# A change to a kernel

A Trainium2 kernel in raw Bass. Each change is traced through the code before it is run; then its result is given, and at the end why.

## The inputs

From the reference program:

~~~python
D_MODEL = 1024
BATCH = 1
SEQ = 512
DEPTH = 1
DEC_BATCH = 8
DEC_SEQ = 4
PAST_LEN = 4096
PAGE_SIZE = 128
S5_WIDTH = D_MODEL // 2
S5_GROUP = 16
S5_GROUPS = S5_WIDTH // S5_GROUP
S5_STATE = 64
RET_HEADS = 4
RET_DK = D_MODEL // 8
RET_DV = D_MODEL // 8
RET_WIDTH = RET_HEADS * RET_DV
RET_CHUNK = 128
MIX_WIDTH = S5_WIDTH + RET_WIDTH
IN_WIDTH = S5_WIDTH + RET_HEADS * (2 * RET_DK + 2 * RET_DV)
IN_SPLITS = (S5_WIDTH,
             S5_WIDTH + RET_HEADS * RET_DK,
             S5_WIDTH + 2 * RET_HEADS * RET_DK,
             S5_WIDTH + 2 * RET_HEADS * RET_DK + RET_WIDTH)
D_FF = ((8 * D_MODEL // 3 + 255) // 256) * 256
N_MOD = 9
ROPE_BASE = 10000.0
EPS = 1e-6
kernel_name = 'hymba_s5_retnet_macaron_adaln_step'
~~~

The reference program's inputs, by name, type and shape:

~~~text
x_prompt: float32 [1, 512, 1024]
x_sample: float32 [8, 4, 1024]
state_ssm_re: float32 [1, 8, 32, 64]
state_ssm_im: float32 [1, 8, 32, 64]
state_ret: float32 [1, 8, 4, 128, 128]
c_prompt: float32 [1, 1024]
c_sample: float32 [8, 1024]
w_ada: float32 [1, 1024, 9216]
b_ada: float32 [1, 9216]
norm_ffn1: float32 [1, 1024]
ffn1_w_in: float32 [1, 1024, 5632]
ffn1_w_out: float32 [1, 2816, 1024]
norm_mix: float32 [1, 1024]
w_in_mix: float32 [1, 1024, 2560]
s5_lambda_re: float32 [1, 32, 64]
s5_lambda_im: float32 [1, 32, 64]
s5_log_dt: float32 [1, 32]
s5_b_re: float32 [1, 32, 64, 16]
s5_b_im: float32 [1, 32, 64, 16]
s5_c_re: float32 [1, 32, 16, 64]
s5_c_im: float32 [1, 32, 16, 64]
s5_d: float32 [1, 512]
s5_w_glu: float32 [1, 512, 1024]
w_out_mix: float32 [1, 1024, 1024]
norm_ffn2: float32 [1, 1024]
ffn2_w_in: float32 [1, 1024, 5632]
ffn2_w_out: float32 [1, 2816, 1024]
w_ada_final: float32 [1024, 2048]
b_ada_final: float32 [2048]
norm_final: float32 [1024]
~~~

## The kernel

This version passes the check below. Parts that the changes do not touch are left out, as marked.

~~~python
from contextlib import ExitStack, contextmanager
import numpy as np
import concourse.bass as bass
from concourse import mybir
F32, F32R = mybir.dt.float32, mybir.dt.float32r
ALU, ACT = mybir.AluOpType, mybir.ActivationFunctionType
P = 128
D_MODEL, SEQ, DEC_BATCH, DEC_SEQ, PAST_LEN = 1024, 512, 8, 4, 4096
D_FF = ((8 * D_MODEL // 3 + 255) // 256) * 256
EPS = 1e-6
DT = D_MODEL // P
HALVES = 2
HP, HS = SEQ // 2, DEC_BATCH * DEC_SEQ // 2
HALF = HP + HS
NS = DEC_BATCH * DEC_SEQ
TOK = SEQ + NS
NC_ = 1 + DEC_BATCH
FT = D_FF // P
HT = FT // 2
KMAX = HT
HEADS, DK, DV = 4, P, P
CT, NT, SEG = 4, 16, 128
ADA_BLOCKS, ADA_UNITS, ADA_N = 22, 4, 512
MOD_TILES = ADA_BLOCKS * 4
SH1, SC1, G1, SH2, SC2, G2, SH3, SC3, G3, SHF, SCF = range(0, MOD_TILES, DT)
UP = [(0, HT, DT), (15, HT, DT), (48, HT, DT), (63, HT, DT)]
DOWN = [(11, 4, HT), (26, 4, HT), (59, 4, HT), (74, 4, HT)]
PROJ_U, PROJ_REST, GLU, OUT = (30, 2, DT), (32, 8, DT), (40, 4, 4), (44, 4, DT)
# ... lines 29 to 52 left out
class Steps:
    def __init__(self, eng, sem):
        self.eng, self.sem, self.base, self.k = eng, sem, 0, 0
    def mark(self, ins):
        ins.then_inc(self.sem, 1)
        self.k += 1
    def wait(self):
        self.eng.wait_ge(self.sem, self.base + self.k)
    def step(self, ins):
        self.mark(ins)
        self.wait()
    @contextmanager
    def loop(self, start, end, per):
        before = self.base + self.k
        with self.eng.Fori(start, end) as i:
            self.base, self.k = (i - start) * per + before, 0
            yield i
            assert self.k == per, (self.k, per)
        self.base, self.k = before + (end - start) * per, 0
def build(nc, a):
    with ExitStack() as ctx:
        def sb(name, shape, dt=F32):
            return ctx.enter_context(nc.sbuf_tensor(name, shape, dt))
        sems = {}
        def sem(name):
            if name not in sems:
                sems[name] = ctx.enter_context(nc.semaphore(name))
            return sems[name]
        x = sb("x", [P, DT, HALVES, HALF])
        h_hi = sb("h_hi", [P, DT, HALVES, HALF], F32R)
        h_lo = sb("h_lo", [P, DT, HALVES, HALF], F32R)
# ... lines 84 to 86 left out
        mod = sb("mod", [P, MOD_TILES, NC_])
# ... lines 88 to 93 left out
        hs32 = root[:].rearrange("p h n -> p (h n)")[:, 0:DT * NS].rearrange("p (t h n) -> p t h n", t=DT, h=HALVES)
        gs = [sb(f"gs{s}", [P, HALVES, HS]) for s in range(2)]
        tmp = [sb(f"tmp{s}", [P, HALVES, HALF]) for s in range(2)]
        h32 = [sb(f"h32_{s}", [P, HALVES, HALF]) for s in range(2)]
# ... lines 98 to 114 left out
        proj = sb("proj", [P, 20, TOK])
        bus = sb("bus", [P, 2, NT, NS])
        norm_tmp, norm_out = (proj[:, n:n + DT].rearrange("p t (h c) -> p t h c", h=HALVES) for n in (DT, 0))
# ... lines 118 to 120 left out
        with ExitStack() as late:
            def lsb(name, shape):
                return late.enter_context(nc.sbuf_tensor(name, shape, F32))
# ... lines 124 to 132 left out
        with ExitStack() as life:
            def rsb(name, shape):
                return life.enter_context(nc.sbuf_tensor(name, shape, F32))
            bu = [rsb(f"bu{s}", [P, 2, 4, SEG]) for s in range(2)]
# ... lines 137 to 140 left out
            swap = rsb("swap", [P, TOK])
        with ExitStack() as life:
            def rsb(name, shape):
                return life.enter_context(nc.sbuf_tensor(name, shape, F32))
            ks = rsb("ks", [P, TOK])
            vt, kt = rsb("vt", [P, 5, DV]), rsb("kt", [P, 5, DK])
            sc = rsb("sc", [P, 10 * P])
# ... lines 148 to 156 left out
        rope = [t[:].rearrange("p h n -> p (h n)") for t in (sumsq, root)]
        vs = rope[0]
        acc = [ctx.enter_context(nc.psum_tensor(f"acc{s}", [P, 2, 512], F32)) for s in range(2)]
        pn = ctx.enter_context(nc.psum_tensor("pn", [P, 2, 512], F32))
# ... lines 161 to 168 left out
        def prompt(t):
            return t[:, :, 0:HP]
        def sample(t):
            return t[:, :, HP:HALF]
# ... lines 173 to 184 left out
        raw_in = [sem(f"raw_in{s}") for s in range(2)]
        hi_ready = [sem(f"hi_ready{s}") for s in range(2)]
        lo_ready = [sem(f"lo_ready{s}") for s in range(2)]
        acc_ready = [sem(f"acc_ready{s}") for s in range(2)]
        acc_free = [sem(f"acc_free{s}") for s in range(2)]
        ada_in = [sem(f"ada_in{u}") for u in range(ADA_UNITS)]
        ada_hi_ready, ada_lo_ready, ada_used = sem("ada_hi_ready"), sem("ada_lo_ready"), sem("ada_used")
        ada_row_ready, ada_turned, mod_ready = sem("ada_row_ready"), sem("ada_turned"), sem("mod_ready")
        prm_in, x_in, b_in, c_in = sem("prm_in"), sem("x_in"), sem("b_in"), sem("c_in")
# ... lines 194 to 199 stand in the diff
        h_lo_ready = [sem("h_lo_even"), sem("h_lo_odd")]
        hs_ready, hs_hi_ready, hs_lo_ready, scaled = sem("hs_ready"), sem("hs_hi_ready"), sem("hs_lo_ready"), sem("scaled")
        hid_hi_ready, hid_lo_ready = sem("hid_hi_ready"), sem("hid_lo_ready")
        y_even, y_odd = sem("y_even"), sem("y_odd")
        stored = sem("stored")
        act_step, dve_step, pool_step = sem("act_step"), sem("dve_step"), sem("pool_step")
        s5_angle, s5_exp, s5_trig, bbar_ready, bbar_turned, lb_ready = (sem(n) for n in (
            "s5_angle", "s5_exp", "s5_trig", "bbar_ready", "bbar_turned", "lb_ready"))
        staged, b_done, bs_done = sem("staged"), sem("b_done"), sem("bs_done")
        bu_ready, bus_ready, y_used = sem("bu_ready"), sem("bus_ready"), sem("y_used")
        bu_used, xi_ready, y_ready = sem("bu_used"), sem("xi_ready"), sem("y_ready")
        z_ready, xr_ready, x_last_ready, lbs_clear = (sem(n) for n in ("z_ready", "xr_ready", "x_last_ready", "lbs_clear"))
        xs_ready, xs_last_ready, ys_ready, y_all = (sem(n) for n in ("xs_ready", "xs_last_ready", "ys_ready", "y_all"))
        gelu_ready, g_hi_ready, g_lo_ready, m_hi_ready, m_lo_ready = (sem(n) for n in (
            "gelu_ready", "g_hi_ready", "g_lo_ready", "m_hi_ready", "m_lo_ready"))
        lcs_staged, krot_ready, qrot_ready, qsw_ready, ksw_ready = (sem(n) for n in (
            "lcs_staged", "krot_ready", "qrot_ready", "qsw_ready", "ksw_ready"))
        m32_ready, r_lo_ready = sem("m32_ready"), sem("r_lo_ready")
# ... lines 218 to 222 left out
        tk_ready, scores_ready, spp_ready, sp_ready, sn_ready, ot_ready, head_stored = (sem(n) for n in (
            "tk_ready", "scores_ready", "spp_ready", "sp_ready", "sn_ready", "ot_ready", "head_stored"))
        eps_ready, table_done, pool_settled, dve_settled = (sem(n) for n in (
# ... lines 226 to 228 left out
        def _(sp):
# ... lines 230 to 335 left out
            sp.wait_ge(head_stored, 16 * 2 * HEADS + 16)
        @block.gpsimd
        def _(pool):
            st = Steps(pool, pool_step)
            def tt(out, in0, in1, op, moving=False):
                if moving:
                    pool.sem_inc(pool_settled, 1)
                return pool.tensor_tensor(out, in0, in1, op)
            def split_lo(pair, s, k):
                pool.wait_ge(hi_ready[s], pair + 1)
                tt(w_lo[s][:, 0:k], w_raw[s][:, 0:k], w_hi[s][:, 0:k].bitcast(F32), ALU.subtract).then_inc(lo_ready[s], 1)
            def split_pairs(phase, start=0):
                first, n, k = phase
                with pool.Fori(start, n) as i:
# ... lines 350 to 357 stand in the diff
                        .then_inc(h_lo_ready[0], 1)
            def normed_phase(j, phase):
                split_lo(phase[0], 0, phase[2])
# ... lines 361 to 368 left out
            pool.sem_inc(sumsq_ready, 1)
# ... lines 370 to 374 left out
            pool.sem_inc(xi_ready, 2)
            def segment(ct, j):
                gi, b = 4 * ct + j, j % 2
                er, ei = et[:, 0, bass.ds(4 * ct, 4), :], et[:, 1, bass.ds(4 * ct, 4), :]
                pa_, pb_ = view4(h32[0]), view4(h32[1])
                pool.wait_ge(z_ready, gi + 1)
                pool.wait_ge(y_ready, gi + 1)
                pool.wait_ge(xi_ready, gi + 2)
# ... lines 383 to 400 stand in the diff
                pool.wait_ge(xi_ready, 4 * ct + 4 + 2)
# ... lines 402 to 408 stand in the diff
            pool.sem_inc(r_lo_ready, 1)
            st.step(pool.memset(epsm[:, :, 0:1], EPS))
            st.step(pool.memset(epsm[:, :, 1:2], -0.5))
            pool.wait_ge(hsm_in, 16)
            def spread_v(h):
                pool.wait_ge(kt_ready, h + 1)
                if not (isinstance(h, int) and h == 0):
# ... lines 416 to 422 stand in the diff
                if not last:
# ... lines 424 to 439 stand in the diff
            split_pairs(DOWN[2])
            split_pairs(UP[3])
            split_pairs(DOWN[3])
        @block.scalar
        def _(act):
            st = Steps(act, act_step)
            def copy(out, in_, scale=1.0):
                return nc.scalar.activation(out, in_, ACT.Copy, scale=scale)
            def split_hi(pair, s, k, first_use=False):
                act.wait_ge(raw_in[s], 16 * pair + 16)
                if not first_use:
                    act.wait_ge(acc_ready[s], pair)
                copy(w_hi[s][:, 0:k], w_raw[s][:, 0:k]).then_inc(hi_ready[s], 1)
            def ada_split(b, u):
                act.wait_ge(ada_in[u], 16 * b + 16)
                if not (isinstance(b, int) and b == 0 and u < 2):
                    act.wait_ge(ada_used, 4 * b + (u - 1))
                copy(ada_hi[u % 2][:], ada_raw[u][:]).then_inc(ada_hi_ready, 1)
            def ada_read(b):
                act.wait_ge(ada_used, 4 * b + 4)
                if not (isinstance(b, int) and b == 0):
                    act.wait_ge(ada_turned, b)
                copy(ada_row, pa[0:2 * NC_, :]).then_inc(ada_row_ready, 1)
# ... lines 463 to 466 left out
            copy(c_split[:, :, 0:NC_], act_c.rearrange("p (t n) -> p t n", n=NC_)).then_inc(c_hi_ready, 1)
# ... lines 468 to 471 left out
            for u in range(2, 4):
                ada_split(0, u)
            ada_read(0)
            act.wait_ge(s5_angle, 1)
# ... lines 476 to 499 stand in the diff
                    if i == 0:
                        act.wait_ge(hs_ready, j + 1)
                        copy(h_hi[:, :, :, HP:HALF], hs32).then_inc(hs_hi_ready, 1)
                    act.wait_ge(tile_ready[1], done)
                    copy(prompt(h_hi[:, odd]), prompt(norm_out[:, odd])).then_inc(h_hi_ready[1], 1)
            def up(phase, block0, normed=False):
                first = phase[0]
                def hidden(f, ada, first_use=False, k_next=DT, split=False):
# ... lines 508 to 514 left out
                    act.wait_ge(acc_ready[0], pair + 1)
                    if not first_use:
                        act.wait_ge(acc_free[1], pair)
# ... lines 518 to 522 left out
                    act.wait_ge(acc_free[1], pair + 1)
                    copy(hid_hi[:, f], h32[0][:]).then_inc(hid_hi_ready, 1)
# ... lines 525 to 534 left out
            def splits(phase, start=0):
                first, n, k = phase
                with act.Fori(start, n - 1) as i:
                    split_hi(i + first, 1, k)
                    split_hi(i + (first + 1), 0, k)
# ... lines 540 to 548 stand in the diff
            st.step(nc.scalar.activation(lc[:, :, 1, :], lc[:, :, 1, :], ACT.Copy, scale=-1.0))
            splits(DOWN[0])
            act.wait_ge(bbar_turned, 1)
            copy(lb[:], pn[:].rearrange("p r (t n) -> p t r n", t=CT)).then_inc(lb_ready, 1)
# ... lines 553 to 558 left out
            def mixer_order(t):
                return (t[:, 0:SEQ].rearrange("p (h n) -> p h n", h=2), t[:, SEQ:TOK].rearrange("p (h n) -> p h n", h=2))
            def read_proj(pair, s, m, func=ACT.Copy):
                act.wait_ge(acc_ready[s], pair + 1)
                out_p, out_s = mixer_order(proj[:, m])
                nc.scalar.activation(out_p, prompt(acc[s]), func)
                return nc.scalar.activation(out_s, sample(acc[s]), func)
# ... lines 566 to 572 left out
            for i in range(PROJ_U[1]):
# ... lines 574 to 576 left out
                read_proj(pair, 0, 2 * i).then_inc(acc_free[0], 1)
                split_hi(pair + 1, 0, DT)
                read_proj(pair, 1, 2 * i + 1).then_inc(acc_free[1], 1)
            act.sem_inc(bu_ready, 1)
            act.sem_inc(bus_ready, 1)
            act.wait_ge(lbs_clear, 1)
            for s in range(2):
                act.wait_ge(acc_free[s], PROJ_REST[0])
            act.wait_ge(lb_ready, 1)
            def stage(ct):
                for i in range(4):
# ... lines 588 to 601 stand in the diff
                     pt[:, 0:2 * 4 * NS].rearrange("p (r t n) -> p r t n", r=2, t=4)).then_inc(bus_ready, 1)
                read_proj(qa, 0, 4 * ct + 4)
                if not first:
                    act.wait_ge(krot_ready, ct)
# ... lines 606 to 613 stand in the diff
                read_proj(qa, 1, 4 * ct + 5)
                act.wait_ge(qrot_ready, ct + 1)
# ... lines 616 to 630 stand in the diff
            channel_tile(CT - 1, GLU[2], last=True)
            split_hi(GLU[0], 1, GLU[2])
            act.wait_ge(krot_ready, CT)
            act.wait_ge(qrot_ready, CT)
            for s in range(2):
                act.wait_ge(acc_free[s], GLU[0])
            def copy_vk(h):
                if not (isinstance(h, int) and h == 0):
                    act.wait_ge(scores_ready, h)
                copy(vs, proj[:, 4 * h + 6]).then_inc(vs_ready, 1)
                copy(ks[:], proj[:, 4 * h + 5]).then_inc(ks_ready, 1)
# ... lines 642 to 647 stand in the diff
                if vk_next:
# ... lines 649 to 660 stand in the diff
            with act.Fori(0, HEADS - 2) as h:
                head(h)
            head(HEADS - 2, vk_next=False)
            head(HEADS - 1, vt_next=False, vk_next=False)
            def glu_tile(i, k_next):
# ... lines 666 to 676 stand in the diff
                glu_tile(i, GLU[2])
            glu_tile(GLU[1] - 1, OUT[2])
            split_hi(OUT[0], 1, OUT[2])
            with act.Fori(1, OUT[1]) as i:
                split_hi(i + OUT[0], 0, DT)
# ... lines 682 to 686 left out
            up(UP[2], 0, normed=True)
            splits(DOWN[2])
            up(UP[3], 0)
            splits(DOWN[3])
# ... lines 691 to 697 stand in the diff
            st = Steps(dve, dve_step)
            v = nc.vector
            tt = v.tensor_tensor
            def ada_lo_split(b, u):
                dve.wait_ge(ada_hi_ready, 4 * b + (u + 1))
                tt(ada_lo[u % 2][:], ada_raw[u][:], ada_hi[u % 2][:].bitcast(F32), ALU.subtract).then_inc(ada_lo_ready, 1)
            def read_mod(b):
                dve.wait_ge(ada_turned, b + 1)
                tt(mod[:, bass.ds(4 * b, 4), :], pt[:, 0:4 * NC_].rearrange("p (t n) -> p t n", n=NC_),
                   prmv("bias")[:, bass.ds(4 * b, 4)].unsqueeze(2).broadcast_to([P, 4, NC_]), ALU.add).then_inc(mod_ready, 1)
# ... lines 708 to 715 left out
            def norm_rstd(j):
                dve.wait_ge(root_ready, j + 1)
                st.mark(v.reciprocal(rms[:, 0:4], rms[:, 0:4]))
                st.step(v.reciprocal(rms[0:HS, 4:6], rms[0:HS, 4:6]))
                ident = prmv("ident")
                v.scalar_tensor_tensor(out=view4(tmp[0]), in0=rms[:, 0:4].unsqueeze(2).broadcast_to([P, 4, P]), scalar=float(D_MODEL),
                                       in1=ident.unsqueeze(1).broadcast_to([P, 4, P]), op0=ALU.mult, op1=ALU.mult)
                v.scalar_tensor_tensor(out=tmp[1][0:HS, :, 0:HS], in0=rms[0:HS, 4:6].unsqueeze(2).broadcast_to([HS, 2, HS]),
                                       scalar=float(D_MODEL), in1=ident[0:HS, 0:HS].unsqueeze(1).broadcast_to([HS, 2, HS]),
                                       op0=ALU.mult, op1=ALU.mult).then_inc(diag_ready, 1)
                dve.wait_ge(rstd_ready, j + 1)
            def norm_samples(out, sc, sh):
                rs = pn[:, :, HP:HALF].unsqueeze(1).broadcast_to([P, DT, HALVES, HS])
                st.step(tt(out, x[:, :, :, HP:HALF], rs, ALU.mult))
                for n, op in ((sc, ALU.mult), (sh, ALU.add)):
                    for h in range(HALVES):
                        o = out[:, :, h].rearrange("p t (b s) -> p t b s", s=DEC_SEQ)
                        by_seq = mod[:, n:n + DT, 1 + 4 * h:5 + 4 * h].unsqueeze(3).broadcast_to([P, DT, 4, DEC_SEQ])
                        ins = tt(o, o, by_seq, op)
                        if n == sc:
                            st.mark(ins)
# ... lines 737 to 766 stand in the diff
                    pair = f + first
                    b = f + block0
# ... lines 769 to 777 left out
                    dve.wait_ge(acc_free[0], pair + 1)
                    dve.wait_ge(acc_ready[1], pair + 1)
                    if not (isinstance(f, int) and f == 0):
                        dve.wait_ge(hid_lo_ready, f + HT * UP.index(phase))
                    tt(h32[0][:], tmp[0][:], acc[1][:, :, 0:HALF], ALU.mult).then_inc(acc_free[1], 1)
                    dve.wait_ge(acc_free[1], pair + 1)
                    dve.wait_ge(hid_hi_ready, f + (HT * UP.index(phase) + 1))
# ... lines 785 to 819 left out
            tt(c_split[:, :, NC_:2 * NC_], h32[0][:, 0, 0:DT * NC_].rearrange("p (t n) -> p t n", n=NC_),
               c_split[:, :, 0:NC_].bitcast(F32), ALU.subtract).then_inc(c_ready, 1)
# ... lines 822 to 830 left out
            for part in TWO_PI:
                st.step(v.scalar_tensor_tensor(out=s5t[:, 2], in0=s5t[:, 4], scalar=-part, in1=s5t[:, 2],
                                               op0=ALU.mult, op1=ALU.add))
            st.step(v.tensor_scalar(s5t[:, 2], s5t[:, 2], PI_LOW, -PI_LOW, ALU.min, ALU.max))
            st.step(v.tensor_scalar(s5t[:, 5], s5t[:, 2], -1.0, None, ALU.mult))
            st.step(tt(s5t[:, 3], s5t[:, 2], s5t[:, 5], ALU.max))
# ... lines 837 to 850 stand in the diff
                st.mark(tt(t0, pr[:, k], pr[:, k], ALU.mult))
                st.step(tt(t1, pi[:, k], pi[:, k], ALU.mult))
                st.step(tt(t0, t0, t1, ALU.add))
                st.step(v.tensor_scalar(t0, t0, -0.5, 1.5, ALU.mult, ALU.add))
                st.mark(tt(pr[:, k], pr[:, k], t0, ALU.mult))
                st.step(tt(pi[:, k], pi[:, k], t0, ALU.mult))
            def s5_constants():
# ... lines 858 to 875 left out
                st.step(tt(t0, t0, t1, ALU.add))
                st.step(tt(s5beta[:, 0], t0, t3, ALU.mult))
                st.mark(tt(t0, s5lam[:, 1], lam[:, 0], ALU.mult))
# ... lines 879 to 885 stand in the diff
            def by_tile(t):
                return flat(t)[:, 0:NT * 32].rearrange("p (t c) -> p t c", t=NT)
            br, bi = by_tile(tmp[0]), by_tile(tmp[1])
            beta_r, beta_i = (s5beta[:, n].unsqueeze(2).broadcast_to([P, NT, 32]) for n in range(2))
# ... lines 890 to 894 left out
            tt(by_tile(h32[1]), by_tile(h32[1]), by_tile(sumsq), ALU.add).then_inc(bbar_ready, 1)
# ... lines 896 to 923 left out
            def read_y(ct, j):
                gi = 4 * ct + j
# ... lines 926 to 929 left out
            def segment(ct, j):
                gi, b = 4 * ct + j, j % 2
# ... lines 932 to 949 left out
                dve.wait_ge(z_ready, gi + 1)
                st.mark(tt(u0, z[b][:, 0], er, ALU.mult))
                st.step(tt(u1, z[b][:, 1], ei, ALU.mult))
                dve.wait_ge(y_ready, gi + 1)
                tt(xc[b][:, 0], u0, u1, ALU.subtract).then_inc(xr_ready, 1)
# ... lines 955 to 963 left out
                else:
                    dve.wait_ge(xr_ready, gi + 1)
                    v.tensor_copy(x_last[:, 0, bass.ds(4 * ct, 4)], xc[1][:, 0, :, SEG - 1]).then_inc(x_last_ready, 1)
                if j >= 2:
# ... lines 968 to 987 stand in the diff
            st.step(v.memset(mv[:], 1.0))
            dve.sem_inc(m32_ready, 1)
# ... lines 990 to 995 stand in the diff
                    dve.wait_ge(o_ready, h)
                tt(qm[:], proj[:, 4 * h + 4, SEQ:TOK].unsqueeze(1).broadcast_to([P, DEC_BATCH, NS]),
# ... lines 998 to 1002 left out
                v.tensor_copy(vt[0:NS, 4], pn[0:NS, 1, DK:DK + DV]).then_inc(kt_ready, 1)
                dve.wait_ge(scores_ready, h + 1)
                at = 0
# ... lines 1006 to 1009 left out
                tt(scs[:], acc[1][0:NS, 0, 2 * P:2 * P + NS], hsv(h, "smask")[0:NS], ALU.mult).then_inc(scm_ready, 1)
# ... lines 1011 to 1068 left out
            dve.sem_inc(y_all, 1)
# ... lines 1070 to 1073 left out
            head_normed(HEADS - 1)
            gated(HEADS - 1)
            def glu_tile(i, first=False):
# ... lines 1077 to 1086 stand in the diff
            with dve.Fori(1, GLU[1]) as i:
                glu_tile(i)
            residuals(OUT, G2, True)
            norm(2, SC3, SH3)
            up(UP[2], 0)
            residuals(DOWN[2], G3, False)
            up(UP[3], 0)
# ... lines 1094 to 1102 stand in the diff
            def unit_of(pair, s, tiles, rhs, first_use=False, ready=None):
                pe.wait_ge(hi_ready[s], pair + 1)
                if not first_use:
                    pe.wait_ge(acc_free[s], pair)
# ... lines 1107 to 1116 left out
                ins.then_inc(acc_ready[s], 1)
# ... lines 1118 to 1132 left out
            def unit(pair, s, k, r_hi, r_lo, first_use=False, ready=None):
                unit_of(pair, s, range(k), lambda t: (r_hi[:, t], r_lo[:, t]), first_use, ready)
# ... lines 1135 to 1151 left out
            def normed(j):
                def ready(t):
# ... lines 1154 to 1157 left out
            def counted(sem_, base):
                return lambda t: pe.wait_ge(sem_, base + t + 1)
            def mean_square(j):
                pe.wait_ge(sumsq_ready, j + 1)
                for h in range(HALVES):
                    for c in range(3):
                        cols = slice(P * c, min(P * (c + 1), HALF))
                        rows, at = (P, 2 * h + c) if c < 2 else (HS, 4 + h)
                        ins = mm(pn[0:rows, 0, HALF + at:HALF + at + 1], sumsq[:, h, cols], prmv("mean")[:, 0:1],
                                 start=True, stop=True)
                ins.then_inc(ms_ready, 1)
                pe.wait_ge(diag_ready, j + 1)
                for h in range(HALVES):
                    mm(pn[:, h, 0:HP], prmv("mean"), view4(tmp[0])[:, 2 * h:2 * h + 2], start=True, stop=True)
                    ins = mm(pn[:, h, HP:HALF], prmv("mean")[0:HS], tmp[1][0:HS, h, 0:HS], start=True, stop=True)
                ins.then_inc(rstd_ready, 1)
            def up(phase, block0, j=None):
# ... lines 1175 to 1192 left out
                ready = None if j is None else normed(j)
# ... lines 1194 to 1203 left out
            def down(phase):
# ... lines 1205 to 1207 left out
                with pe.Fori(1, n) as i:
                    unit(i + first, 0, k, hid_hi, hid_lo)
                    unit(i + first, 1, k, hid_hi, hid_lo)
            pe.wait_ge(prm_in, 16)
            pe.wait_ge(c_ready, 1)
# ... lines 1213 to 1226 stand in the diff
            for r in range(2):
                for t in range(CT):
                    ins = nc.tensor.transpose(pn[:, r, P * t:P * (t + 1)], flat(h32[r])[:, P * t:P * (t + 1)], prmv("ident"))
# ... lines 1230 to 1236 left out
            pe.sem_inc(y_ready, 2)
            def b_u(ct, j):
                pe.wait_ge(bu_ready, 4 * ct + (j + 1))
                for r in range(2):
                    for t in range(4):
                        ins = mm(pn[:, r, SEG * t:SEG * (t + 1)], lbs[:, r, t], proj[:, ct, SEG * j:SEG * (j + 1)],
                                 start=True, stop=True)
                ins.then_inc(b_done, 1)
# ... lines 1245 to 1253 left out
            def channel_tile(ct, first=False, last=False):
                qa = 2 * ct + PROJ_REST[0]
                pe.wait_ge(bus_ready, ct + 1)
                for r in range(2):
# ... lines 1258 to 1278 stand in the diff
            pe.wait_ge(staged, 1)
            b_u(0, 0)
            channel_tile(0, first=True)
            with pe.Fori(1, CT - 1) as ct:
# ... lines 1283 to 1293 left out
            for s in range(2):
                pe.wait_ge(acc_free[s], GLU[0])
# ... lines 1296 to 1315 left out
            def middle(h):
# ... lines 1317 to 1327 left out
                for qt in range(4):
                    for t in range(qt + 1):
                        at = sum(SEQ - P * n for n in range(t)) + P * (qt - t)
# ... lines 1331 to 1337 left out
            def back(h, last=False):
# ... lines 1339 to 1343 left out
                nc.tensor.transpose(pn[:, 1, 2 * P:2 * P + NS], on[0:NS, 4], ident[0:NS, 0:NS]).then_inc(ot_ready, 1)
# ... lines 1345 to 1349 left out
            pe.wait_ge(y_all, 1)
            with pe.Fori(1, HEADS - 1) as h:
                middle(h)
# ... lines 1353 to 1360 stand in the diff
                unit(i + GLU[0], 1, GLU[2], h_hi, h_lo)
            def mixed(t):
                return (h_hi[:, t], h_lo[:, t]) if t >= CT else (glu_hi[:, t], glu_lo[:, t])
            def mixed_ready(t):
                if t >= CT:
                    pe.wait_ge(r_lo_ready, t - CT + 2)
# ... lines 1367 to 1412 left out
def kernel(**inputs):
# ... lines 1414 to 1416 left out
    one = {n: t[0] if t.shape[0] == 1 and n not in ("x_prompt", "c_prompt") else t for n, t in v.items()}
    def tiled(w, k, m, order):
        return np.ascontiguousarray(w.reshape(k + m).transpose(order))
    feeds = {}
# ... lines 1421 to 1424 left out
    for n in (1, 2):
        w = one[f"ffn{n}_w_in"]
        feeds[f"ffn{n}_up"] = tiled(w, (DT, P), (2, FT, P), (3, 2, 1, 0, 4)).reshape(FT, 2, P, DT * P)
        w = one[f"ffn{n}_w_out"]
        feeds[f"ffn{n}_down"] = np.ascontiguousarray(
# ... lines 1430 to 1436 stand in the diff
    prm = np.zeros((P, PRM_N), np.float32)
    def put(name, t):
        prm[:, slice(*PRM[name])] = t.reshape(P, -1)
# ... lines 1440 to 1482 left out
~~~

## The check

Each version is built for the chip and then run in the instruction-level simulator with its race detector on. The run must end, and the outputs must be finite and agree with the reference within bounds. A version can fail by a data race, a semaphore race, a deadlock, NaN or inf, wrong values, a read of memory that it has not written, or a refusal by the build. The simulator fills memory that was never written with NaN and refuses most reads of bytes that still belong to an earlier tile.

## Change 1, to the kernel above

~~~diff
--- before.py
+++ after.py
@@ -194,6 +194,7 @@
         rope_in, h0_in, hc_in, s0_in, hsm_in = sem("rope_in"), sem("h0_in"), sem("hc_in"), sem("s0_in"), sem("hsm_in")
         silu_c, c_hi_ready, c_ready = sem("silu_c"), sem("c_hi_ready"), sem("c_ready")
         sumsq_ready, ms_ready, root_ready = sem("sumsq_ready"), sem("ms_ready"), sem("root_ready")
+        scale1_ready = sem("scale1_ready")
         diag_ready, rstd_ready = sem("diag_ready"), sem("rstd_ready")
         tile_ready = [sem("tile_even"), sem("tile_odd")]
         h_hi_ready = [sem("h_hi_even"), sem("h_hi_odd")]
@@ -350,8 +351,6 @@
                     split_lo(i + first, 0, k)
                     split_lo(i + first, 1, k)
             def norm_lo(j):
-                pool.wait_ge(hs_hi_ready, j + 1)
-                tt(h_lo[:, :, :, HP:HALF], hs32, h_hi[:, :, :, HP:HALF].bitcast(F32), ALU.subtract).then_inc(hs_lo_ready, 1)
                 for i in range(DT // 2):
                     pool.wait_ge(h_hi_ready[0], DT // 2 * j + i + 1)
                     tt(prompt(h_lo[:, 2 * i]), prompt(norm_out[:, 2 * i]), prompt(h_hi[:, 2 * i]).bitcast(F32), ALU.subtract)\
@@ -383,18 +382,21 @@
                 st.mark(tt(pa_, z[b][:, 0], ei, ALU.mult, moving=True))
                 st.step(tt(pb_, z[b][:, 1], er, ALU.mult))
                 tt(xc[b][:, 1], pa_, pb_, ALU.add).then_inc(xi_ready, 1)
+            def rotate(m, swapped, ct, rotated):
+                pool.wait_ge(swapped, ct + 1)
+                tile = proj[:, m]
+                st.mark(tt(tile, tile, rope[0], ALU.mult, moving=True))
+                st.step(tt(swap[:], swap[:], rope[1], ALU.mult))
+                tt(tile, tile, swap[:], ALU.add, moving=True).then_inc(rotated, 1)
             def channel_tile(ct, k_next):
                 qa = 2 * ct + PROJ_REST[0]
                 split_lo(qa, 1, DT)
                 segment(ct, 0)
                 split_lo(qa + 1, 0, DT)
-                pool.wait_ge(qsw_ready, ct + 1)
-                q_tile = proj[:, 4 * ct + 4]
-                st.mark(tt(q_tile, q_tile, rope[0], ALU.mult, moving=True))
-                st.step(tt(swap[:], swap[:], rope[1], ALU.mult))
-                tt(q_tile, q_tile, swap[:], ALU.add, moving=True).then_inc(qrot_ready, 1)
+                rotate(4 * ct + 4, qsw_ready, ct, qrot_ready)
                 segment(ct, 1)
                 split_lo(qa + 1, 1, DT)
+                rotate(4 * ct + 5, ksw_ready, ct, krot_ready)
                 segment(ct, 2)
                 split_lo(qa + 2, 0, k_next)
                 segment(ct, 3)
@@ -402,7 +404,7 @@
                 pool.tensor_copy(x_last[:, 1, bass.ds(4 * ct, 4)], xc[1][:, 1, :, SEG - 1]).then_inc(x_last_ready, 1)
             split_lo(PROJ_REST[0], 0, DT)
             pool.wait_ge(rope_in, 32)
-            with st.loop(0, CT - 1, 10) as ct:
+            with st.loop(0, CT - 1, 12) as ct:
                 channel_tile(ct, DT)
             channel_tile(CT - 1, GLU[2])
             split_lo(GLU[0], 1, GLU[2])
@@ -416,7 +418,7 @@
                     pool.wait_ge(snp_ready, h)
                 tt(vm[0:NS], vt[0:NS, 4, :].unsqueeze(1).broadcast_to([NS, DEC_BATCH, DV]),
                    hsv(h, "bmask")[0:NS].unsqueeze(2).broadcast_to([NS, DEC_BATCH, DV]), ALU.mult, moving=True).then_inc(vm_ready, 1)
-            def head(h, last=False):
+            def head(h, split_g=False, last=False):
                 pool.wait_ge(mv_ready, h + 1)
                 st.step(tt(hrstd[:], mv[:, :, 1:2], epsm[:, :, 0:1], ALU.add))
                 tt(hrstd[:], hrstd[:], epsm[:, :, 1:2], ALU.pow).then_inc(hrstd_ready, 1)
@@ -424,16 +426,19 @@
                     spread_v(h + 1)
                 pool.wait_ge(r_hi_ready, h + 1)
                 tt(h_lo[:, h + 4], tmp[1][:], h_hi[:, h + 4].bitcast(F32), ALU.subtract, moving=True).then_inc(r_lo_ready, 1)
-                pool.wait_ge(g_hi_ready, h + 1)
-                for n, part in ((HP, prompt), (HS, sample)):
-                    at = 0 if part is prompt else SEQ
-                    ins = tt(part(h_lo[:, h]), proj[:, h, at:at + 2 * n].rearrange("p (h n) -> p h n", h=2),
-                             part(h_hi[:, h]).bitcast(F32), ALU.subtract, moving=True)
-                ins.then_inc(g_lo_ready, 1)
+                if split_g:
+                    for m in (2 * h, 2 * h + 1):
+                        pool.wait_ge(g_hi_ready, m + 1)
+                        for n, part in ((HP, prompt), (HS, sample)):
+                            at = 0 if part is prompt else SEQ
+                            ins = tt(part(h_lo[:, m]), proj[:, m, at:at + 2 * n].rearrange("p (h n) -> p h n", h=2),
+                                     part(h_hi[:, m]).bitcast(F32), ALU.subtract, moving=True)
+                        ins.then_inc(g_lo_ready, 1)
             spread_v(0)
-            with st.loop(0, HEADS - 1, 1) as h:
-                head(h)
-            head(HEADS - 1, last=True)
+            with st.loop(0, HEADS // 2, 1) as h:
+                head(h, split_g=True)
+            for h in range(HEADS // 2, HEADS):
+                head(h, last=(h == HEADS - 1))
             split_pairs(GLU, 1)
             split_pairs(OUT)
             normed_phase(2, UP[2])
@@ -476,24 +481,30 @@
             nc.scalar.activation(s5r[:], s5t[:, 1], ACT.Exp)
             nc.scalar.activation(s5pow[:, 1, 0], s5t[:, 2], ACT.Sin)
             nc.scalar.activation(s5pow[:, 0, 0], s5t[:, 3], ACT.Sin).then_inc(s5_trig, 1)
-            with act.Fori(1, 4) as b:
-                for u in range(4):
-                    ada_split(b, u)
-                ada_read(b)
-            split_hi(UP[0][0], 0, DT, first_use=True)
             def norm_root(j):
                 if j == 0:
                     nc.scalar.activation(hrstd[:, 0], eps_t[:], ACT.Sqrt)
                 act.wait_ge(ms_ready, j + 1)
                 nc.scalar.activation(rms[:, 0:4], pn[:, 0, HALF:HALF + 4], ACT.Sqrt, bias=eps_t[:])
                 nc.scalar.activation(rms[0:HS, 4:6], pn[0:HS, 0, HALF + 4:HALF + 6], ACT.Sqrt, bias=eps_t[0:HS]).then_inc(root_ready, 1)
+            def ada_block(b):
+                for u in range(4):
+                    ada_split(b, u)
+                ada_read(b)
+            with act.Fori(1, 3) as b:
+                ada_block(b)
+            act.wait_ge(eps_ready, 1)
+            norm_root(0)
+            ada_block(3)
+            split_hi(UP[0][0], 0, DT, first_use=True)
+            split_hi(UP[0][0], 1, DT, first_use=True)
             def odd_tile(m, out, in_):
                 return nc.scalar.activation(prompt(out), prompt(in_), ACT.Identity, bias=mod[:, m[1], 0:1], scale=mod[:, m[0], 0:1])
             def norm_hi(j, sc, sh):
                 for i in range(DT // 2):
                     done = DT // 2 * j + i + 1
                     even, odd = 2 * i, 2 * i + 1
-                    act.wait_ge(scaled, done)
+                    act.wait_ge(scaled, 5 * j + i + 2)
                     odd_tile((odd + sc, odd + sh), norm_out[:, odd], norm_tmp[:, odd]).then_inc(tile_ready[1], 1)
                     act.wait_ge(tile_ready[0], done)
                     copy(prompt(h_hi[:, even]), prompt(norm_out[:, even])).then_inc(h_hi_ready[0], 1)
@@ -540,9 +551,7 @@
                 split_hi(first + n - 1, 1, k)
                 if first + n < PAIRS:
                     split_hi(first + n, 0, k_tiles(first + n))
-            split_hi(UP[0][0], 1, DT, first_use=True)
-            act.wait_ge(eps_ready, 1)
-            norm_root(0)
+            act.wait_ge(scale1_ready, 1)
             norm_hi(0, SC1, SH1)
             up(UP[0], 4, normed=True)
             act.wait_ge(c_in, 16)
@@ -588,14 +597,14 @@
                     r = slice(32 * i, 32 * i + 32)
                     ins = copy(lbs[r, :, i, :], lb[r, ct])
                 ins.then_inc(staged, 1)
+            def read_bu(ct, j):
+                gi = 4 * ct + j
+                act.wait_ge(b_done, gi + 1)
+                act.wait_ge(bu_used, gi + 1)
+                copy(bu[j % 2][:], pn[:].rearrange("p r (t n) -> p r t n", t=4)).then_inc(bu_ready, 1)
             def channel_tile(ct, k_next, first=False, last=False):
                 qa = 2 * ct + PROJ_REST[0]
-                def read_bu(j):
-                    gi = 4 * ct + j
-                    act.wait_ge(b_done, gi + 1)
-                    act.wait_ge(bu_used, gi + 1)
-                    copy(bu[j % 2][:], pn[:].rearrange("p r (t n) -> p r t n", t=4)).then_inc(bu_ready, 1)
-                read_bu(0)
+                read_bu(ct, 1)
                 split_hi(qa, 1, DT)
                 act.wait_ge(bs_done, ct + 1)
                 copy(bus[:, :, bass.ds(4 * ct, 4), :],
@@ -606,8 +615,8 @@
                 read_swapped(0).then_inc(qsw_ready, 1)
                 act.wait_ge(qsw_ready, ct + 1)
                 act.sem_inc(acc_free[0], 1)
+                read_bu(ct, 2)
                 split_hi(qa + 1, 0, DT)
-                read_bu(1)
                 if not first:
                     act.wait_ge(y_ready, 4 * ct + 2)
                 copy(lcs[:], lc[:, bass.ds(4 * ct, 4)]).then_inc(lcs_staged, 1)
@@ -616,15 +625,17 @@
                 read_swapped(1).then_inc(ksw_ready, 1)
                 act.wait_ge(ksw_ready, ct + 1)
                 act.sem_inc(acc_free[1], 1)
-                split_hi(qa + 1, 1, DT)
-                read_bu(2)
-                read_proj(qa + 1, 0, 4 * ct + 6).then_inc(acc_free[0], 1)
-                split_hi(qa + 2, 0, k_next)
-                read_bu(3)
+                read_bu(ct, 3)
                 if not last:
                     stage(ct + 1)
+                split_hi(qa + 1, 1, DT)
+                read_proj(qa + 1, 0, 4 * ct + 6).then_inc(acc_free[0], 1)
+                if not last:
+                    read_bu(ct + 1, 0)
+                split_hi(qa + 2, 0, k_next)
                 read_proj(qa + 1, 1, 4 * ct + 7, ACT.Silu).then_inc(acc_free[1], 1)
             stage(0)
+            read_bu(0, 0)
             channel_tile(0, DT, first=True)
             with act.Fori(1, CT - 1) as ct:
                 channel_tile(ct, DT)
@@ -642,6 +653,12 @@
             def read_vt(h):
                 act.wait_ge(tv_ready, h + 1)
                 copy(vt[:, 0:4], acc[1][:, 1].rearrange("p (t n) -> p t n", t=4)).then_inc(vt_ready, 1)
+            def gelu(m):
+                nc.scalar.activation(proj[:, m], proj[:, m], ACT.Gelu_apprx_tanh).then_inc(gelu_ready, 1)
+                act.wait_ge(gelu_ready, m + 1)
+                in_p, in_s = mixer_order(proj[:, m])
+                copy(prompt(h_hi[:, m]), in_p)
+                copy(sample(h_hi[:, m]), in_s).then_inc(g_hi_ready, 1)
             def head(h, vt_next=True, vk_next=True):
                 if vt_next:
                     read_vt(h + 1)
@@ -649,12 +666,10 @@
                     copy_vk(h + 2)
                 act.wait_ge(m32_ready, h + 2)
                 copy(h_hi[:, h + 4], tmp[1][:]).then_inc(r_hi_ready, 1)
-                act.wait_ge(y_all, 1)
-                nc.scalar.activation(proj[:, h], proj[:, h], ACT.Gelu_apprx_tanh).then_inc(gelu_ready, 1)
-                act.wait_ge(gelu_ready, h + 1)
-                in_p, in_s = mixer_order(proj[:, h])
-                copy(prompt(h_hi[:, h]), in_p)
-                copy(sample(h_hi[:, h]), in_s).then_inc(g_hi_ready, 1)
+                if vk_next:
+                    act.wait_ge(y_all, 1)
+                    gelu(2 * h)
+                    gelu(2 * h + 1)
             copy_vk(0)
             read_vt(0)
             copy_vk(1)
@@ -666,11 +681,11 @@
                 pair = i + GLU[0]
                 if not (isinstance(i, int) and i == 0):
                     split_hi(pair, 1, GLU[2])
-                act.wait_ge(acc_ready[1], pair + 1)
-                act.wait_ge(acc_free[0], pair)
-                nc.scalar.activation(tmp[0][:], acc[1][:, :, 0:HALF], ACT.Sigmoid).then_inc(acc_free[1], 1)
+                act.wait_ge(acc_ready[0], pair + 1)
+                act.wait_ge(acc_free[1], pair)
+                nc.scalar.activation(tmp[0][:], acc[0][:, :, 0:HALF], ACT.Sigmoid).then_inc(acc_free[0], 1)
                 split_hi(pair + 1, 0, k_next)
-                act.wait_ge(acc_free[0], pair + 1)
+                act.wait_ge(acc_free[1], pair + 1)
                 copy(glu_hi[:, i], h32[0][:]).then_inc(m_hi_ready, 1)
             glu_tile(0, GLU[2])
             with act.Fori(1, GLU[1] - 1) as i:
@@ -691,7 +706,7 @@
             norm_root(3)
             for i in range(DT // 2):
                 odd = 2 * i + 1
-                act.wait_ge(scaled, DT // 2 * 3 + i + 1)
+                act.wait_ge(scaled, 5 * 3 + i + 2)
                 odd_tile((odd + SCF, odd + SHF), x[:, odd], norm_tmp[:, odd]).then_inc(y_odd, 1)
         @block.vector
         def _(dve):
@@ -737,30 +752,35 @@
                     if n == sc:
                         st.wait()
                 return ins
-            def scaled_tiles(i):
-                tt(norm_tmp[:, 2 * i:2 * i + 2, :, 0:HP], x[:, 2 * i:2 * i + 2, :, 0:HP],
-                   pn[:, :, 0:HP].unsqueeze(1).broadcast_to([P, 2, HALVES, HP]), ALU.mult).then_inc(scaled, 1)
-            def even_tile(j, i, out, sc, sh):
-                dve.wait_ge(scaled, DT // 2 * j + i + 1)
-                m = 2 * i
+            steps = ((0,), (1,), (2, 3), (4, 5), (6, 7))
+            def scaled_tiles(tiles):
+                lo, n = tiles[0], len(tiles)
+                tt(norm_tmp[:, lo:lo + n, :, 0:HP], x[:, lo:lo + n, :, 0:HP],
+                   pn[:, :, 0:HP].unsqueeze(1).broadcast_to([P, n, HALVES, HP]), ALU.mult).then_inc(scaled, 1)
+            def even_tile(j, m, out, sc, sh):
+                dve.wait_ge(scaled, 5 * j + (1, 3, 4, 5)[m // 2])
                 return v.tensor_scalar(prompt(out), prompt(norm_tmp[:, m]), mod[:, m + sc, 0:1], mod[:, m + sh, 0:1], ALU.mult, ALU.add)
-            def norm(j, sc, sh):
-                norm_rstd(j)
-                def odd_lo(i):
-                    m = 2 * i + 1
-                    dve.wait_ge(h_hi_ready[1], DT // 2 * j + i + 1)
+            def norm(j, sc, sh, scaled_before=False):
+                if not scaled_before:
+                    norm_rstd(j)
+                def odd_lo(m):
+                    dve.wait_ge(h_hi_ready[1], DT // 2 * j + m // 2 + 1)
                     tt(prompt(h_lo[:, m]), prompt(norm_out[:, m]), prompt(h_hi[:, m]).bitcast(F32), ALU.subtract)\
                         .then_inc(h_lo_ready[1], 1)
-                for i in range(DT // 2):
-                    scaled_tiles(i)
-                    even_tile(j, i, norm_out[:, 2 * i], sc, sh).then_inc(tile_ready[0], 1)
-                    if i == 0:
-                        if j:
-                            dve.wait_ge(hs_lo_ready, j)
-                        norm_samples(hs32, sc, sh).then_inc(hs_ready, 1)
+                for tiles in steps:
+                    if not scaled_before:
+                        scaled_tiles(tiles)
+                    m = tiles[0]
+                    if m % 2 == 0:
+                        even_tile(j, m, norm_out[:, m], sc, sh).then_inc(tile_ready[0], 1)
+                        if m:
+                            odd_lo(m - 1)
+                        else:
+                            norm_samples(hs32, sc, sh).then_inc(hs_ready, 1)
                     else:
-                        odd_lo(i - 1)
-                odd_lo(DT // 2 - 1)
+                        dve.wait_ge(hs_hi_ready, j + 1)
+                        tt(h_lo[:, :, :, HP:HALF], hs32, h_hi[:, :, :, HP:HALF].bitcast(F32), ALU.subtract).then_inc(hs_lo_ready, 1)
+                odd_lo(DT - 1)
             def up(phase, block0, before_last=None):
                 first = phase[0]
                 def hidden(f, ada, turned=None):
@@ -837,14 +857,21 @@
             v.tensor_scalar(s5t[:, 3], s5t[:, 3], -1.0, float(np.pi / 2), ALU.mult, ALU.add).then_inc(s5_angle, 1)
             ada_lo_split(0, 2)
             ada_lo_split(0, 3)
-            with dve.Fori(1, 4) as b:
+            def ada_block(b):
                 ada_lo_split(b, 0)
                 ada_lo_split(b, 1)
                 read_mod(b - 1)
                 ada_lo_split(b, 2)
                 ada_lo_split(b, 3)
+            with dve.Fori(1, 3) as b:
+                ada_block(b)
+            norm_rstd(0)
+            for tiles in steps:
+                scaled_tiles(tiles)
+            ada_block(3)
             read_mod(3)
             scale_mod(0, SC1, 4)
+            dve.sem_inc(scale1_ready, 1)
             pr, pi = s5pow[:, 0], s5pow[:, 1]
             t0, t1, t2, t3 = (s5t[:, n] for n in (4, 5, 6, 7))
             def unit_length(k):
@@ -879,7 +906,7 @@
                 st.step(tt(t1, t2, lam[:, 1], ALU.mult))
                 st.step(tt(t0, t0, t1, ALU.subtract))
                 st.step(tt(s5beta[:, 1], t0, t3, ALU.mult))
-            norm(0, SC1, SH1)
+            norm(0, SC1, SH1, scaled_before=True)
             up(UP[0], 4, before_last=s5_constants)
             halve_gate(G1, 13)
             dve.wait_ge(b_in, 32)
@@ -968,20 +995,11 @@
                     read_y(ct, j - 2)
                 elif not (isinstance(ct, int) and ct == 0):
                     read_y(ct - 1, j + 2)
-            def rotate_k(ct):
-                dve.wait_ge(ksw_ready, ct + 1)
-                k_tile = proj[:, 4 * ct + 5]
-                st.mark(tt(k_tile, k_tile, rope[0], ALU.mult))
-                st.step(tt(swap[:], swap[:], rope[1], ALU.mult))
-                tt(k_tile, k_tile, swap[:], ALU.add).then_inc(krot_ready, 1)
             def channel_tile(ct):
                 for j in range(4):
                     segment(ct, j)
-                    if j == 2:
-                        rotate_k(ct)
-            dve.wait_ge(rope_in, 32)
             channel_tile(0)
-            with st.loop(1, CT, 4 * 7 + 3 * 6 + 2) as ct:
+            with st.loop(1, CT, 4 * 7 + 3 * 6) as ct:
                 channel_tile(ct)
             read_y(CT - 1, 2)
             read_y(CT - 1, 3)
@@ -990,6 +1008,7 @@
             dve.sem_inc(head_stored, 16)
             dve.wait_ge(hsm_in, 16)
             dve.wait_ge(qrot_ready, CT)
+            dve.wait_ge(krot_ready, CT)
             def operands(h):
                 dve.wait_ge(hc_in, 16 * h + 16)
                 if not (isinstance(h, int) and h == 0):
@@ -1077,10 +1096,10 @@
                 pair = i + GLU[0]
                 if not first:
                     dve.wait_ge(m_lo_ready, i)
+                dve.wait_ge(acc_free[0], pair + 1)
+                dve.wait_ge(acc_ready[1], pair + 1)
+                tt(h32[0][:], tmp[0][:], acc[1][:, :, 0:HALF], ALU.mult).then_inc(acc_free[1], 1)
                 dve.wait_ge(acc_free[1], pair + 1)
-                dve.wait_ge(acc_ready[0], pair + 1)
-                tt(h32[0][:], tmp[0][:], acc[0][:, :, 0:HALF], ALU.mult).then_inc(acc_free[0], 1)
-                dve.wait_ge(acc_free[0], pair + 1)
                 dve.wait_ge(m_hi_ready, i + 1)
                 tt(glu_lo[:, i], h32[0][:], glu_hi[:, i].bitcast(F32), ALU.subtract).then_inc(m_lo_ready, 1)
             glu_tile(0, first=True)
@@ -1094,9 +1113,11 @@
             residuals(DOWN[3], G3, True)
             norm_rstd(3)
             st.step(norm_samples(x[:, :, :, HP:HALF], SCF, SHF))
-            for i in range(DT // 2):
-                scaled_tiles(i)
-                even_tile(3, i, x[:, 2 * i], SCF, SHF).then_inc(y_even, 1)
+            for tiles in steps:
+                scaled_tiles(tiles)
+                m = tiles[0]
+                if m % 2 == 0:
+                    even_tile(3, m, x[:, m], SCF, SHF).then_inc(y_even, 1)
         @block.tensor
         def _(pe):
             mm = nc.tensor.matmul
@@ -1213,14 +1234,17 @@
             pe.wait_ge(c_hi_ready, 1)
             for u in range(4):
                 ada_unit(0, u)
-            with pe.Fori(1, 4) as b:
+            def ada_block(b):
                 ada_unit(b, 0)
                 ada_unit(b, 1)
                 ada_turn(b - 1)
                 ada_unit(b, 2)
                 ada_unit(b, 3)
+            with pe.Fori(1, 3) as b:
+                ada_block(b)
+            mean_square(0)
+            ada_block(3)
             ada_turn(3)
-            mean_square(0)
             up(UP[0], 4, j=0)
             down(DOWN[0])
             pe.wait_ge(bbar_ready, 1)
@@ -1258,21 +1282,21 @@
                     for t in range(4):
                         ins = mm(pt[:, (4 * r + t) * NS:(4 * r + t + 1) * NS], lbs[:, r, t], proj[:, ct, SEQ:TOK], start=True, stop=True)
                 ins.then_inc(bs_done, 1)
+                b_u(ct, 1)
                 unit(qa, 0, DT, h_hi, h_lo)
-                b_u(ct, 1)
                 if not first:
                     c_x(ct - 1, 3)
+                b_u(ct, 2)
                 unit(qa, 1, DT, h_hi, h_lo)
-                b_u(ct, 2)
                 pe.wait_ge(lcs_staged, ct + 1)
                 c_x(ct, 0)
+                b_u(ct, 3)
                 unit(qa + 1, 0, DT, h_hi, h_lo)
-                b_u(ct, 3)
                 c_x(ct, 1)
-                unit(qa + 1, 1, DT, h_hi, h_lo)
                 if not last:
                     pe.wait_ge(staged, ct + 2)
                     b_u(ct + 1, 0)
+                unit(qa + 1, 1, DT, h_hi, h_lo)
                 c_x(ct, 2)
                 if last:
                     c_x(ct, 3)
@@ -1353,8 +1377,9 @@
                 front(h + 1)
                 back(h)
             middle(HEADS - 1)
+            pe.wait_ge(sn_ready, HEADS)
+            unit(GLU[0], 0, GLU[2], h_hi, h_lo, ready=counted(g_lo_ready, 0))
             back(HEADS - 1, last=True)
-            unit(GLU[0], 0, GLU[2], h_hi, h_lo, ready=counted(g_lo_ready, 0))
             unit(GLU[0], 1, GLU[2], h_hi, h_lo)
             with pe.Fori(1, GLU[1]) as i:
                 unit(i + GLU[0], 0, GLU[2], h_hi, h_lo)
@@ -1430,7 +1455,7 @@
             w.reshape(2, HT, P, DT, P).transpose(0, 3, 2, 1, 4)).reshape(2 * 4, 2, P, HT * P)
     order = list(range(CT)) + [CT + HEADS * part + h for h in range(HEADS) for part in range(4)]
     feeds["w_in"] = tiled(one["w_in_mix"], (DT, P), (20, P), (2, 1, 0, 3))[order].reshape(10, 2, P, DT * P)
-    feeds["w_glu"] = tiled(one["s5_w_glu"], (4, P), (2, 4, P), (3, 2, 1, 0, 4)).reshape(4, 2, P, 4 * P)
+    feeds["w_glu"] = tiled(one["s5_w_glu"], (4, P), (2, 4, P), (3, 2, 1, 0, 4))[:, ::-1].reshape(4, 2, P, 4 * P)
     feeds["w_out"] = tiled(one["w_out_mix"], (DT, P), (DT, P), (2, 1, 0, 3)).reshape(4, 2, P, DT * P)
     wa = np.concatenate([one["w_ada"], v["w_ada_final"]], 1)
     feeds["ada"] = tiled(wa, (4, 2, P), (ADA_BLOCKS, ADA_N), (3, 0, 2, 1, 4)).reshape(ADA_BLOCKS, 4, P, 2 * ADA_N)
~~~

### Trace

1. Hunks in the diff's order.
- New semaphore `scale1_ready`.
- Pool `norm_lo` loses the sample split; DVE takes it over.
- Pool gains `rotate` for q and k on `swap` and `proj`; the loop count goes from 10 to 12.
- Pool `head(split_g)` splits two gelu tiles per trip in heads 0 and 1.
- Act: `norm_root(0)` moves between ada blocks 2 and 3, both first `split_hi` calls come earlier, and the `scaled` thresholds change.
- Act channel tile: `read_bu` and `stage` move earlier, and gelu becomes paired.
- Act and DVE GLU exchange `acc[0]` and `acc[1]`, and `w_glu` is reversed.
- DVE: five scaling steps; norm 0 is scaled before ada block 3; `rotate_k` is removed, with its `rope_in` wait; a `krot_ready` wait is added.
- PE: `mean_square(0)` comes earlier, `b_u` is reordered, and GLU unit 0 precedes the last `back`.

2. Scaled counts. The steps (0), (1), (2,3), (4,5), (6,7) give values 1 to 5. Even tiles 0, 2, 4, 6 wait for 1, 3, 4, 5. Odd tiles 1, 3, 5, 7 wait on Act for `5 * j + i + 2` = 2, 3, 4, 5. The final norm starts at 15 and reaches 20. All agree, provided the left-out norm 1 goes through `norm` as norms 0 and 2 do.

3. Does the norm handshake hang? DVE: scale 0, even 0, `hs_ready`, scale 1, then wait `hs_hi_ready`. Act needs scaled 2, `tile_ready[0]` 1 and `hs_ready`, all issued before that wait. `odd_lo(1)` waits for `h_hi_ready[1]` 1, from Act trip i=0. `odd_lo(3)` waits for 2, and by then scaled 3 and even 2 are issued. The last, `odd_lo(7)`, waits for 4. No cycle.

4. Sample split on DVE. It reads `hs32`, written by DVE; `hs_ready`, then Act's copy, then `hs_hi_ready` orders completion of that write. The removed `hs_lo_ready` wait guarded a Pool reader that no longer exists. The reader is now DVE itself, earlier on a queue that the Trainium skill's PSUM page calls strict FIFO, and many completion waits lie between norms. The operand has three free dims in SBUF, as on Pool. `hs_lo_ready` still rises once per norm, for PE's use.

5. Prologue order. PE: blocks 1 and 2, `mean_square(0)`, block 3, `ada_turn(3)`. Act: blocks 1 and 2, `norm_root(0)`, block 3. `ada_read(2)` needs `ada_used` 12 and `ada_turned` 2, the latter from turn(1) in PE block 2. Then `ms_ready`, `root_ready`, `diag_ready`, `rstd_ready` pass in the same order on all three engines. DVE scales and starts block 3; `read_mod(2)` waits for `ada_turned` 3, from `ada_turn(2)`, which PE issues inside block 3. No hang. `rstd` stays in `pn`, while ada uses `pa` and `pt`, so the late `norm_samples` finds it intact.

6. Is `ada_row` of block 2 live across the diagonal writes? `ada_turn(2)` runs after `mean_square(0)`, and `ada_row` is a view whose base is left out. If it lay in `tmp`, `norm_rstd` would overwrite it. The deciding line is not printed. Likewise `norm_tmp` is `proj[:, 8:16]`, written while ada block 3 runs; the ada buffers' places are not printed. SP's prefetch of later ada blocks already overlapped norm 0 unless a hidden wait held it. These remain open, without evidence of fault.

7. `scale1_ready`. Act used to learn of `mod` through `scaled`; now `dve.sem_inc(scale1_ready, 1)` follows `scale_mod(0, SC1, 4)`. A bare increment is no completion signal by the Trainium skill's PSUM page, so it depends on whether `scale_mod` ends in `st.step`. That body is left out. Printed siblings such as `st.step(v.memset(mv[:], 1.0))` before `dve.sem_inc(m32_ready, 1)` use the stepping form. Open, and a real dependence: `norm_rstd`'s step no longer follows it either.

8. Rotation. q: Act writes `swap`, `qsw_ready`; Pool rotates; Act waits `qrot_ready` ct+1 before `read_swapped(1)`. k: `ksw_ready`, Pool, `krot_ready`; Act waits `krot_ready` ct in the next tile. The marked product and the swap product are both waited on before the final add. Pool has waited `rope_in` 32. Pool steps: 4*2 + 2*2 = 12. DVE loses two: 4*7 + 3*6. DVE now waits `krot_ready` CT.

9. Channel tile, first trip. PE: b_u(0,0), bs, b_u(0,1) (wants `bu_ready` 2, after read_bu(0,0) on top of the preset 1), unit, b_u(0,2) (wants 3), unit, c_x(0,0), b_u(0,3) (wants 4). Act: read_bu 0, 1, split, bus copy, read_bu 2, q and k, read_bu 3. Each b_u precedes its read, and each read precedes the next b_u.

10. Middle trip. read_bu(ct,3) needs c_x(ct,0) past on PE, hence segment(ct,0) on DVE and Pool. Pool reaches it after `split_lo(qa,1)`, whose `split_hi` Act issued early. `qrot_ready` needs `split_lo(qa+1,0)`, also issued before Act's wait. Pool then waits at `split_lo(qa+1,1)` for Act past read_bu 3, which wants DVE segment 1 and `y_ready` 4ct+2, from c_x(ct-1,3). Nothing there needs Pool's segment 2. read_bu(ct+1,0) needs `staged` ct+2, c_x(ct,1) and DVE segment 2, all reachable. The last trip skips stage and the next read on both engines.

11. `stage(ct+1)` overwrites `lbs`. Before it Act waited `bs_done` ct+1 and, in read_bu(ct,3), `b_done` 4ct+4. Every reader of the old `lbs` has finished.

12. Gelu pairs. Act loops h=0, 1 and makes m=0..3 after `y_all`; Pool waits `g_hi_ready` 1, 2, then 3, 4. `g_lo_ready` reaches 4. Pool's loop count of 1 per head holds; heads 2 and 3 use plain counts. `y_all` covers all four tiles.

13. PE's GLU unit 0 before `back(HEADS - 1)`. It writes `acc[0]` after `sn_ready` HEADS. The printed tail of `back` writes `pn`; the rest of `middle` and `back` is left out. The four g tiles depend on heads 0 and 1, whose backs PE has issued, so this wait does not circle.

14. GLU swap. `[:, ::-1]` exchanges the halves, so slot 0 carries the gate. Act takes sigmoid of `acc[0]` and frees it; DVE waits `acc_free[0]` and `acc_ready[1]`, multiplies and frees `acc[1]`. `tmp[0]` is reused after `acc_free[1]` pair. The mathematics is unchanged and the counts match.

15. Weighing. No printed line shows a fault. The riskiest new access is Act's read of the scaled `mod`, closed by the `scale1_ready` wait if the hidden `scale_mod` steps. Next are `ada_row`'s place and the use of `acc[0]` in the last head, which `pe.wait_ge(sn_ready, HEADS)` appears meant to close. The forecast is a pass; a data race at one of those places is the alternative.

Verdict before the run: it passes the check (chance of passing: 71 in 100).

### Result

The version passed the check.

## Why change 1 passed

A near version failed with a data race:

~~~text
RaceCondition: Single-core race (core 0)
WRITE(mod) without proper synchronization with prior op READ(mod) which is Activation instruction #32, but this WRITE is only synchronized with Activation instructions through #29.
Prior Instruction I-1219 : ACT Activation wait:S[scaled]>=2 out=[dt.float32@proj_set+544:[[10880, 128], [272, 2], [1, 256]]] in=[dt.float32@proj_set+4896:[[10880, 128], [272, 2], [1, 256]], dt.float32@mod_set+9:[[792, 128], [1, 1]], dt.float32@mod_set+81:[[792, 128], [1, 1]], 0] func=ActivationFunctionType.Identity  update:S[tile_odd]++1
[cut]
~~~

From that version to this one:

~~~diff
--- before.py
+++ after.py
@@ -195,4 +195,5 @@
         silu_c, c_hi_ready, c_ready = sem("silu_c"), sem("c_hi_ready"), sem("c_ready")
         sumsq_ready, ms_ready, root_ready = sem("sumsq_ready"), sem("ms_ready"), sem("root_ready")
+        scale1_ready = sem("scale1_ready")
         diag_ready, rstd_ready = sem("diag_ready"), sem("rstd_ready")
         tile_ready = [sem("tile_even"), sem("tile_odd")]
@@ -551,4 +552,5 @@
                 if first + n < PAIRS:
                     split_hi(first + n, 0, k_tiles(first + n))
+            act.wait_ge(scale1_ready, 1)
             norm_hi(0, SC1, SH1)
             up(UP[0], 4, normed=True)
@@ -870,4 +872,5 @@
             read_mod(3)
             scale_mod(0, SC1, 4)
+            dve.sem_inc(scale1_ready, 1)
             pr, pi = s5pow[:, 0], s5pow[:, 1]
             t0, t1, t2, t3 = (s5t[:, n] for n in (4, 5, 6, 7))
~~~

The most exposed place is the early scaling. `scaled_tiles` now runs before `ada_block(3)`, `read_mod(3)` and `scale_mod(0, SC1, 4)`, so a full `scaled` count says nothing about those later writes to `mod`. In the kernel before the change, `norm(0, SC1, SH1)` scaled after `scale_mod`, so Act's wait on `scaled` also covered `mod`. Here `dve.sem_inc(scale1_ready, 1)` follows `scale_mod`, and `act.wait_ge(scale1_ready, 1)` stands before `norm_hi(0, SC1, SH1)`.

The near version lacks only those lines and the declaration. Its message names Act's `Identity` with `wait:S[scaled]>=2`, reading `mod_set+9` and `mod_set+81`. With nine columns per tile these are tiles 1 and 9, the bias and scale of `odd_tile` for tile 1. The write to `mod` was ordered only through Activation #29, and the read is #32. The writing instruction is not shown; likely it is `read_mod` or `scale_mod`.

The deciding rule comes from the message and the code: a count raised before a write cannot order a reader of that write. Whether the bare increment marks completion of `scale_mod` depends on its left-out body. The PSUM page of the Trainium skill calls a trailing sequencer increment no completion signal, so the write has to be known complete before it; and a simulator pass is no proof for a chip (not run).

The trace in hindsight. The forecast was right. Step 7 decided it: Act "used to learn of `mod` through `scaled`", and `scale1_ready` replaces that; step 15 ranked it first. Step 9 is false where it orders Act as "read_bu 2, q and k, read_bu 3": the q read and `read_swapped(0)` come before `read_bu(ct, 2)`, and only k lies between reads 2 and 3. Its semaphore counts stand. Step 1 is false where it says that both first `split_hi` calls come earlier: in issue order they still follow ada block 3, and they now come after `norm_root(0)` where they came before it; only the second call's place in the text moves up, past definitions. Nothing in the verdict rests on it. Steps 6, 7 and 13 rest on left-out lines (the place of `ada_row`, the body of `scale_mod`, the rest of `middle` and `back`), and step 10's need for DVE segment 1 rests on an unprinted `bu_used` start. The pass settles these for the simulator only.

To carry over. When work that raises a semaphore is moved ahead of other writes, list everything its waiters read and check that each later write, here to `mod`, is ordered before those reads, as by an increment that follows its completion and a wait for it.
